# A change to a kernel

A Trainium2 kernel in raw Bass. Each change is traced through the code before it is run; then its result is given, and at the end why.

## The inputs

From the reference program:

~~~python
D_MODEL = 1024
BATCH = 1
SEQ = 128
DEPTH = 2
DEC_BATCH = 1
DEC_SEQ = 512
PAST_LEN = 128
GRID_W = 64
N_MIXERS = 2
N_A_LAYERS = (DEPTH + 1) // 2
N_B_LAYERS = DEPTH // 2
EXPAND = 2
D_INNER = EXPAND * D_MODEL
HYENA_ORDER = 2
FILTER_EMB = 33
FILTER_BANDS = (FILTER_EMB - 1) // 2
FILTER_HIDDEN = 64
DECAY_TARGET = 1e-2
FAST_DECAY_PCT = 0.3
SLOW_DECAY_PCT = 1.5
MIN_DECAY = math.log(DECAY_TARGET) / SLOW_DECAY_PCT
MAX_DECAY = math.log(DECAY_TARGET) / FAST_DECAY_PCT
HEAD_SIZE = 64
N_HEADS = D_INNER // HEAD_SIZE
DECAY_LORA = 64
ICLR_LORA = 64
N_SHIFT_MIX = 6
NORM_EPS = 1e-6
GN_EPS = 64e-5
kernel_name = "hyena_rwkv7_prefix_diffusion_step"
~~~

The reference program's inputs, by name, type and shape:

~~~text
x_prompt: float32 [1, 128, 1024]
x_sample: float32 [1, 512, 1024]
state_rwkv_fwd: float32 [1, 1, 32, 64, 64]
state_rwkv_bwd: float32 [1, 1, 32, 64, 64]
c: float32 [1, 1024]
c_ctx: float32 [1024]
ada_w: float32 [2, 1024, 3072]
ada_b: float32 [2, 3072]
norm_pre: float32 [2, 1024]
norm_post: float32 [2, 1024]
hy_w_in: float32 [1, 1024, 8192]
hy_b_in: float32 [1, 8192]
hy_conv_w: float32 [1, 3, 6144]
hy_conv_b: float32 [1, 6144]
hy_f_w1: float32 [1, 33, 64]
hy_f_b1: float32 [1, 64]
hy_f_w2: float32 [1, 64, 64]
hy_f_b2: float32 [1, 64]
hy_f_w3: float32 [1, 64, 64]
hy_f_b3: float32 [1, 64]
hy_f_freq: float32 [1, 64]
hy_f_w4: float32 [1, 64, 8192]
hy_fft_bias: float32 [1, 2, 2048]
hy_w_out: float32 [1, 2048, 1024]
hy_b_out: float32 [1, 1024]
rw_mu: float32 [1, 6, 1024]
rw_w_r: float32 [1, 1024, 2048]
rw_w_k: float32 [1, 1024, 2048]
rw_w_v: float32 [1, 1024, 2048]
rw_w_z: float32 [1, 1024, 2048]
rw_w0: float32 [1, 2, 2048]
rw_w1: float32 [1, 2, 1024, 64]
rw_w2: float32 [1, 2, 64, 2048]
rw_a0: float32 [1, 2, 2048]
rw_a1: float32 [1, 2, 1024, 64]
rw_a2: float32 [1, 2, 64, 2048]
rw_k_k: float32 [1, 2048]
rw_k_a: float32 [1, 2048]
rw_r_k: float32 [1, 2, 32, 64]
rw_gn_w: float32 [1, 2048]
rw_gn_b: float32 [1, 2048]
rw_w_o: float32 [1, 2048, 1024]
~~~

## The kernel

This version passes the check below. Parts that the changes do not touch are left out, as marked.

~~~python
import concourse.bass as bass
from concourse import mybir
from contextlib import ExitStack
import numpy as np
F32 = mybir.dt.float32
ALU = mybir.AluOpType
ACT = mybir.ActivationFunctionType
MUL, ADD, SUB = ALU.mult, ALU.add, ALU.subtract
P = 128
D = 1024
E = 2048
LS, LP = 512, 128
# ... lines 13 to 20 left out
C = 64
NC = T // C
CS = LS // C
# ... lines 24 to 28 left out
DECAY_MAX = float(np.exp(-0.5))
# ... lines 30 to 42 left out
class Steps:
    def __init__(self, nc, stack, name, marks, by=1):
        self.sem = stack.enter_context(nc.semaphore(name))
# ... lines 46 to 51 left out
    def did(self, ins, label=None):
        ins.then_inc(self.sem, self.by)
        self.n += self.by
        if not self.marks.get("counted"):
            self.marks[self.name, "round"] = max(self.n, self.per())
            if label is not None:
                self.marks[self.name, label] = self.n
        return ins
# ... lines 60 to 65 left out
    def here(self, i=None):
        return self.n if i is None else i * self.per() + (self.per() + self.n)
# ... lines 68 to 79 left out
    def tt(out, a, b, op):
        return nc.vector.tensor_tensor(out, a, b, op)
# ... lines 82 to 84 left out
def modulation(nc, A, G, M):
    mm, stt, ts, tt, act = make_ops(nc)
    ps, tab, col = G["ps"], G["tab"], G["col"]
    with ExitStack() as st:
        sb = lambda n, s: st.enter_context(nc.sbuf_tensor(n, s, F32))
# ... lines 90 to 103 left out
        with nc.Block() as block:
# ... lines 105 to 182 left out
            def _(v):
                def link(ins, label=None):
                    dv_.did(ins, label)
                    v.wait_ge(dv_.sem, dv_.here())
# ... lines 187 to 204 left out
def load_norm(nc, A, G, M, l, hT):
    mm, stt, ts, tt, act = make_ops(nc)
    ps, tab = G["ps"], G["tab"]
    with ExitStack() as st:
        sb = lambda n, s: st.enter_context(nc.sbuf_tensor(f"{n}{l}", s, F32))
# ... lines 210 to 212 left out
        with nc.Block() as block:
# ... lines 214 to 219 left out
            def _(a):
                for j in range(NT):
                    a.wait_ge(sx[j], 16)
                    if j:
                        a.wait_ge(ac_.sem, ac_.here())
# ... lines 225 to 233 left out
            def _(v):
                def link(ins, label=None):
                    dv_.did(ins, label)
                    v.wait_ge(dv_.sem, dv_.here())
# ... lines 238 to 253 left out
def filter_hidden(nc, A, G, M):
    mm, stt, ts, tt, act = make_ops(nc)
# ... lines 256 to 259 left out
    with ExitStack() as st:
        sb = lambda n, s: st.enter_context(nc.sbuf_tensor(n, s, F32))
# ... lines 262 to 267 left out
        with nc.Block() as block:
# ... lines 269 to 283 left out
            def _(v):
                def link(ins, label=None):
                    dv_.did(ins, label)
                    v.wait_ge(dv_.sem, dv_.here())
# ... lines 288 to 302 left out
def hyena_in(nc, A, G, M, hT):
    mm, stt, ts, tt, act = make_ops(nc)
# ... lines 305 to 307 left out
    with ExitStack() as st:
        sb = lambda n, s: st.enter_context(nc.sbuf_tensor(n, s, F32))
# ... lines 310 to 321 left out
        with nc.Block() as block:
# ... lines 323 to 394 left out
            def _(v):
# ... lines 396 to 399 left out
                with v.Fori(0, KE) as i:
                    def link(ins, label=None):
                        dv_.did(ins, label)
                        v.wait_ge(dv_.sem, dv_.here(i))
# ... lines 404 to 419 left out
def hyena_conv(nc, A, G, M):
    mm, stt, ts, tt, act = make_ops(nc)
# ... lines 422 to 428 left out
    with ExitStack() as st:
        sb = lambda n, s: st.enter_context(nc.sbuf_tensor(n, s, F32))
# ... lines 431 to 454 left out
        with nc.Block() as block:
# ... lines 456 to 557 left out
            def _(v):
                dv_.start(v)
                with v.Fori(0, NB) as i:
                    cnt = [0]
                    def link(ins, label=None):
                        dv_.did(ins, label)
                        v.wait_ge(dv_.sem, dv_.here(i))
# ... lines 565 to 655 left out
def out_proj(nc, A, G, M, l, w_dram):
    mm, stt, ts, tt, act = make_ops(nc)
# ... lines 658 to 660 left out
    with ExitStack() as st:
        sb = lambda n, s: st.enter_context(nc.sbuf_tensor(f"{n}{l}", s, F32))
# ... lines 663 to 675 left out
        with nc.Block() as block:
# ... lines 677 to 715 left out
            def _(v):
                def link(ins, label=None):
                    dv_.did(ins, label)
                    v.wait_ge(dv_.sem, dv_.here())
# ... lines 720 to 737 left out
            def _(a):
                for j in range(NT):
                    a.wait_ge(dv_.sem, dv_.now(("oj", 1, j)))
                    if j:
                        a.wait_ge(ac_.sem, ac_.here())
# ... lines 743 to 745 left out
def rwkv_in(nc, A, G, M, hT):
    mm, stt, ts, tt, act = make_ops(nc)
# ... lines 748 to 753 left out
    with ExitStack() as st:
        sb = lambda n, s: st.enter_context(nc.sbuf_tensor(n, s, F32))
# ... lines 756 to 772 left out
        with nc.Block() as block:
# ... lines 774 to 787 left out
            def _(v):
                dv_.start(v)
                def link(ins, label=None):
                    mx.did(ins, label)
                    v.wait_ge(mx.sem, mx.here())
# ... lines 793 to 869 left out
            @block.gpsimd
            def _(po):
                for u in range(U):
                    po.sem_inc(s_f[u], 1)
                for bi, b in enumerate(BIG):
                    with po.Fori(0, ROUNDS) as i:
                        for u in range(U):
                            if b == "z":
                                po.wait_ge(dv_.sem, dv_.now(("z", u), i))
                            else:
                                po.wait_ge(ac_[b].sem, ac_[b].now(("out", u), i))
                            po.dma_start(A["rkvz_d"][bi, bass.ds(i * U * P + u * P, P), :], out[u][:, :]).then_inc(s_o[u], 16)
                        for u in range(U):
                            po.wait_ge(s_o[u], (bi * ROUNDS + i) * 16 + 16)
                            po.sem_inc(s_f[u], 1)
                for u in range(U):
                    po.wait_ge(s_o[u], 16 * ROUNDS * 4)
def rwkv_scan(nc, A, G, M):
    mm, stt, ts, tt, act = make_ops(nc)
    ps, tab, col = G["ps"], G["tab"], G["col"]
    T_ = lambda n: tab[:, TAB[n][0]:TAB[n][1]]
    ident, heads, chunk = T_("ident"), T_("heads"), T_("chunk")
    between = T_("between").rearrange("p (l n) -> p l n", l=LEVELS)
    chosen = T_("chosen").rearrange("p (l n) -> p l n", l=LEVELS)
    HALVES = (slice(0, 64), slice(64, 128))
    NU = 2 * NC
    GROUPS = [slice(4 * g, 4 * g + 4) for g in range(NU // 4)]
    G4 = [(0, 4), (4, 4), (8, 2)]
    SIDES = [slice(d * NC + c0, d * NC + c0 + n) for d in range(2) for c0, n in G4]
    side_of = lambda u: [u < us.stop for us in SIDES].index(True)
    RING = 6
    JOBS = [("V", g, "act") for g in range(3)]
    JOBS += [(n, g, "act") for n in ("tb", "tk", "ta") for g in range(5)]
    JOBS += [(n, g, "dve") for g in range(6) for n in ("Mb", "Mk")]
    JOBS += [("XV", g, "act") for g in range(3)] + [("CT", g, "act") for g in range(3)]
    FILL = {(2, 0): [("XV", 3)], (2, 1): [("XV", 4)]}
    for lv in range(1, LEVELS):
        JOBS += [((n, lv), g, "dve") for g in range(3) for n in "TY"] + [(n, g, "act") for n, g in FILL.get((lv, 0), [])]
        JOBS += [(("Z", lv), g, "dve") for g in range(3)] + [(n, g, "act") for n, g in FILL.get((lv, 1), [])]
    JOBS += [("TX", g, "act") for g in range(5)] + [("TA", g, "act") for g in range(5)]
    BANK = {(n, g): q % RING for q, (n, g, _) in enumerate(JOBS)}
    OWNER = {(n, g): e for n, g, e in JOBS}
    LORAS = [(1, 0), (1, 1), (0, 0), (0, 1)]
    LORA_AT = [(3, 1), (4, 0), (4, 1), (5, 0)]
    unit = lambda d, c: d * NC + c
    CHAINS = [("s", 0, list(range(CS)), 0), ("s", 1, list(range(CS - 1, -1, -1)), 0),
              ("p", 0, list(range(CS, NC)), 0), ("p", 1, list(range(NC - 1, CS - 1, -1)), 2)]
# ... lines 917 to 923 stand in the diff
    with ExitStack() as st:
        sb = lambda n, s: st.enter_context(nc.sbuf_tensor(n, s, F32))
        r, k, v, z = (sb(f"e_{n}", [P, T]) for n in "rkvz")
        pcl, gpc = sb("e_pc", [P, 8]), sb("e_gpc", [P, 2])
        omka = sb("e_omka", [P, 1])
        lw2, la2 = sb("e_w2", [P, P]), sb("e_a2", [P, P])
        two = lambda n: [sb(f"e_{n}{d}", [P, T]) for d in range(2)]
        ld, kd = two("ld"), two("kd")
        decays = sb("e_decays", [P, 2, 2, T])
        e3, e1 = ([decays[:, q, d, :] for d in range(2)] for q in range(2))
# ... lines 934 to 940 stand in the diff
        At, Bt, Kt = (sb(f"e_{n}t", [P, NU, P]) for n in "abk")
        V = sb("e_Vt", [P, NC, P])
        QA, AK = sb("QA", [P, NU, 2, P]), sb("AK", [P, NU, 2, P])
        Q, Arb, Aak, Ark = QA[:, :, 0, :], QA[:, :, 1, :], AK[:, :, 0, :], AK[:, :, 1, :]
        BDv, S_at = Q, Aak
        F = Q[:, NC:NU, :]
        M1, CT, TX = sb("M1", [P, NC, P]), sb("CT", [P, NC, P]), sb("TX", [P, NU, P])
        C_ = M1
        TA = At
        Sd = sb("Sd", [P, 4, P])
        S0, Sfin = sb("S0", [P, 2, P]), sb("Sfin", [P, 2, P])
        st0, stn = sb("st0", [P, 2, P]), sb("stn", [P, 2, P])
        names = ("r", "k", "v", "z", "w2", "a2", "st")
        s_l = {n: st.enter_context(nc.semaphore(f"scan_loaded_{n}")) for n in names}
        s_y = st.enter_context(nc.semaphore("scan_y_stored"))
        s_n = st.enter_context(nc.semaphore("scan_state_stored"))
        s_fy = st.enter_context(nc.semaphore("scan_y_buffer_free"))
        s_fn = st.enter_context(nc.semaphore("scan_state_buffer_free"))
        s_z = st.enter_context(nc.semaphore("scan_cleared"))
        kinds = lambda what: {n: Steps(nc, st, f"scan_{what}_{n}", M) for n in ("pe", "act", "dve")}
        main, prep, post = kinds("main"), kinds("prep"), kinds("post")
        wide = ps[:, 6:8, :].rearrange("p b n -> p (b n)")
        half = lambda a, h: a[HALVES[h], :].rearrange("p (c t) -> p c t", t=C)
        def waits(eng):
            return lambda s, label, i: eng.wait_ge(s.sem, s.now(label, i))
        def rounds(eng, body):
            body(0, False, True)
            with eng.Fori(1, KE - 1) as i:
                body(i, True, True)
            body(KE - 1, True, False)
        def begin(*steps):
            for s in steps:
                s.n = 0
        def skip(eng, s, n):
            eng.sem_inc(s.sem, n)
            s.n += n
        with nc.Block() as block:
            @block.sync
            def _(sp):
                sp.wait_ge(s_z, 6)
                def load_keys(j):
                    ch = bass.ds(j * P, P)
                    rows = A["rkvz_d"]
                    sp.wait_ge(prep["dve"].sem, prep["dve"].before("ar", j))
                    sp.dma_start(k[:, :], rows[1, ch, :]).then_inc(s_l["k"], 16)
                    for n, src, dst in (("w2", "rw_w2", lw2), ("a2", "rw_a2", la2)):
                        sp.dma_start(dst[:, :], A[src][0].rearrange("z r e -> (z r) e")[:, ch]).then_inc(s_l[n], 16)
                def load_rest(j, i=None):
# ... lines 989 to 994 left out
                    for d, src in enumerate(("state_rwkv_fwd", "state_rwkv_bwd")):
                        state = A[src][0, 0].rearrange("h v k -> (h v) k")
                        for h in range(2):
                            sp.dma_start(st0[HALVES[h], d, HALVES[h]], state[bass.ds(j * P + 64 * h, 64), :]).then_inc(s_l["st"], 16)
                def body(i, has_post, has_prep):
                    if has_prep:
# ... lines 1001 to 1004 left out
                    if has_prep:
# ... lines 1006 to 1010 left out
            def _(po):
                for a in (BDar[:, :, :, :].rearrange("p c q n -> p (c q n)"), BDb[:, :, :].rearrange("p c n -> p (c n)"),
                          BDk[:, :, :].rearrange("p c n -> p (c n)"), st0[:, :, :].rearrange("p c n -> p (c n)"),
# ... lines 1014 to 1022 left out
                def body(i, has_post, has_prep):
# ... lines 1024 to 1026 left out
                    for d, n in enumerate(("new_state_fwd", "new_state_bwd")):
                        rows = A[n][0, 0].rearrange("h v k -> (h v) k")
                        for h in range(2):
                            po.dma_start(rows[bass.ds(i * P + 64 * h, 64), :], stn[HALVES[h], d, HALVES[h]]).then_inc(s_n, 16)
# ... lines 1031 to 1036 left out
            @block.tensor
            def _(pe):
                wait = waits(pe)
                for s in (main, prep, post):
                    s["pe"].start(pe)
                pe.wait_ge(s_z, 6)
                def lora(q, d, j):
                    w_, lo = ((lw2, "wlo"), (la2, "alo"))[q]
                    mm(wide[:, 0:LS], w_[HALVES[d], :], G[lo][HALVES[d], 0:LS])
                    prep["pe"].did(mm(wide[:, LS:T], w_[HALVES[d], :], G[lo][HALVES[d], LS:T]), ("lora", q, d))
                def norms(j):
                    wait(prep["act"], "kk2", j)
                    mm(wide[:, 0:LS], heads, e2[1][:, 0:LS])
                    prep["pe"].did(mm(wide[:, LS:T], heads, e2[1][:, LS:T]), "ss")
                def states(j):
                    wait(prep["act"], "norm", j)
                    pe.wait_ge(s_l["st"], j * 64 + 64)
                    for d in range(2):
                        last = nc.tensor.transpose(ps[:, 6, d * P:(d + 1) * P], st0[:, d, :], ident)
                    prep["pe"].did(last, "S0")
                def head_sum(src, label):
                    mm(wide[:, 0:LS], heads, src[:, 0:LS])
                    post["pe"].did(mm(wide[:, LS:T], heads, src[:, LS:T]), label)
                def body(i, has_post, has_prep):
                    j = i + 1
                    D_ = lambda label: wait(main["dve"], label, i)
                    A_ = lambda label: wait(main["act"], label, i)
                    def last_of(waits):
                        for e in ("dve", "act"):
                            labels = [label for owner, label in waits if owner == e]
                            if labels:
                                wait(main[e], max(labels, key=main[e].mark), i)
                    def job(n, g, units, fill, after=()):
                        after = list(after)
                        q = JOBS.index((n, g, OWNER[n, g]))
                        if q == 0:
                            pe.wait_ge(main["dve"].sem, main["dve"].before("O", i))
                            pe.wait_ge(main["act"].sem, main["act"].before("stn", i))
                        elif q >= RING:
                            pn, pg, owner = JOBS[q - RING]
                            after.append((owner, (pn, pg)))
                        last_of(after)
                        width = P
                        for c, u in enumerate(range(units.start, units.stop)):
                            last = fill(ps[:, BANK[n, g], c * width:(c + 1) * width], u)
                        main["pe"].did(last, (n, g))
                    wait(prep["act"], "BDv", i)
# ... lines 1084 to 1090 stand in the diff
                    both = lambda u: decays[:, :, u // NC, u % NC * C:(u % NC + 1) * C]
                    for g, us in enumerate(SIDES):
                        job("Mb", g, us, lambda out, u: mm(out, BDb[:, u, :], both(u)))
                        job("Mk", g, us, lambda out, u: mm(out, BDk[:, u, :], both(u)))
                    def scores_v(g):
                        job("XV", g, GROUPS[g], lambda out, u: mm(out, Aak[:, u, :], V[:, u % NC, :]),
                            (("act", ("V", 2)), ("dve", ("Mk", side_of(4 * g + 3)))))
                    for g in range(3):
                        scores_v(g)
                    chunks = [slice(c0, c0 + n) for c0, n in G4]
                    for g, cs in enumerate(chunks):
                        job("CT", g, cs, lambda out, c: nc.tensor.transpose(out, C_[:, c, :], ident), (("dve", ("C", g)),))
                    def fill(lv, part):
                        for n, g in FILL.get((lv, part), []):
                            scores_v(g)
                        if (lv, part) == (1, 1):
                            if has_post:
                                wait(prep["act"], "S0", i)
                                head_sum(o, "mean")
                            else:
                                skip(pe, post["pe"], 2)
                        if (lv, part) == (2, 1) and has_post:
                            wait(post["act"], "sq", i)
                            head_sum(osq, "var")
                        if (lv, part) in LORA_AT and has_prep:
                            n = LORA_AT.index((lv, part))
                            if n:
                                wait(prep["act"], ("lora", *LORAS[n - 1]), j)
                            else:
                                if has_post:
                                    wait(post["dve"], "varv", i)
                                else:
                                    wait(prep["act"], "S0", i)
                                pe.wait_ge(s_l["w2"], j * 16 + 16)
                                pe.wait_ge(s_l["a2"], j * 16 + 16)
                            lora(*LORAS[n], j)
                    for lv in range(1, LEVELS):
                        for g, cs in enumerate(chunks):
                            job(("T", lv), g, cs, lambda out, c: nc.tensor.transpose(out, F[:, c, :], ident),
                                (("dve", "F0" if lv == 1 else (("Z", lv - 1), g)),))
                            job(("Y", lv), g, cs, lambda out, c: mm(out, CT[:, c, :], M1[:, c, :]),
                                (("dve", ("M1", lv, g)), ("act", ("CT", g))))
                        fill(lv, 0)
                        for g, cs in enumerate(chunks):
                            job(("Z", lv), g, cs, lambda out, c: mm(out, M2T[:, c, :], Y[:, c, :]),
                                (("dve", (("T", lv), g)), ("dve", (("Y", lv), g))))
                        fill(lv, 1)
                    for g, us in enumerate(GROUPS):
                        job("TX", g, us, lambda out, u: mm(out, Q[:, u, :], TX[:, u, :]), (("dve", ("Q", g)), ("act", ("XV", g))))
                    if has_prep:
# ... lines 1141 to 1145 left out
                    if has_prep:
# ... lines 1147 to 1172 left out
                    for n, chains in enumerate(STEPS):
# ... lines 1174 to 1183 left out
                        o_terms(2 * n, O_QUOTA)
# ... lines 1185 to 1191 left out
                        o_terms(2 * n + 1, O_QUOTA)
# ... lines 1193 to 1196 left out
                    if has_prep:
# ... lines 1198 to 1205 left out
                norms(0)
                states(0)
                def counted(i, has_post, has_prep):
                    begin(main["pe"], post["pe"], prep["pe"])
                    body(i, has_post, has_prep)
                rounds(pe, counted)
                begin(post["pe"])
                pe.wait_ge(main["dve"].sem, main["dve"].now("O", KE - 1))
                head_sum(o, "mean")
                wait(post["act"], "sq", KE)
                head_sum(osq, "var")
            @block.scalar
            def _(a):
                wait = waits(a)
                for s in (main, prep, post):
                    s["act"].start(a)
                flat = lambda x: x.rearrange("p c n -> p (c n)")
                def sigmoid(q, d, j):
                    wait(prep["pe"], ("lora", q, d), j)
                    wait(prep["dve"], "pcl", j)
                    dst = (ld, kd)[q][d]
                    prep["act"].did(act(dst[:, :], wide[:, 0:T], ACT.Sigmoid, bias=pcl[:, 2 * q + d:2 * q + d + 1]), ("lora", q, d))
                def norm(j):
                    wait(prep["pe"], "ss", j)
                    wait(post["dve"], "bonus_in", j - 1)
                    prep["act"].did(act(kr[:, :], wide[:, 0:T], ACT.Sqrt), "norm")
                def scaled_keys(j):
                    wait(prep["dve"], "pcl", j)
                    a.wait_ge(s_l["k"], j * 16 + 16)
                    prep["act"].did(act(kk[:, :], k[:, :], ACT.Copy, scale=pcl[:, 4:5]), "kx")
                    prep["act"].did(act(e2[1][:, :], k[:, :], ACT.Square, scale=pcl[:, 4:5]), "kk2")
                def exps(j):
                    for d in range(2):
                        wait(prep["dve"], ("c", d), j)
                        prep["act"].did(act(e2[d][:, :], e1[d][:, :], ACT.Exp, scale=DECAY_MAX))
                        prep["act"].did(act(e3[d][:, :], e3[d][:, :], ACT.Exp, scale=-DECAY_MAX))
                        a.wait_ge(prep["act"].sem, prep["act"].here(j))
                        prep["act"].did(act(e1[d][:, :], e1[d][:, :], ACT.Exp, scale=-DECAY_MAX), ("exp", d))
                def values(j):
                    a.wait_ge(s_l["v"], j * 16 + 16)
                    for h in range(2):
                        prep["act"].did(act(BDv[HALVES[h], 0:NC, HALVES[h]], half(v, h), ACT.Copy), "BDv")
                def expand(label, dst, src, after, j):
                    for d in range(2):
                        wait(prep["dve"], (after, d), j)
                        us = slice(d * NC, (d + 1) * NC)
# ... lines 1252 to 1259 stand in the diff
                def states(j):
                    wait(prep["pe"], "S0", j)
                    prep["act"].did(act(flat(S0[:, :, :]), ps[:, 6, 0:2 * P], ACT.Copy), "S0")
                def body(i, has_post, has_prep):
                    begin(main["act"], post["act"], prep["act"])
                    j = i + 1
                    def take(n, g, dst):
                        wait(main["pe"], (n, g), i)
                        size = dst.shape[1] * P
                        main["act"].did(act(dst, ps[:, BANK[n, g], 0:size].rearrange("p (c n) -> p c n", n=P), ACT.Copy), (n, g))
                    for g, (c0, n) in enumerate(G4):
                        take("V", g, V[:, c0:c0 + n, :])
                    for n, dst in (("tb", Bt), ("tk", Kt), ("ta", At)):
                        for g, us in enumerate(GROUPS):
                            take(n, g, dst[:, us, :])
                    for g in range(3):
                        take("XV", g, TX[:, GROUPS[g], :])
                    for g, (c0, n) in enumerate(G4):
                        take("CT", g, CT[:, c0:c0 + n, :])
                    if has_prep:
                        scaled_keys(j)
                    if not has_post:
                        skip(a, post["act"], 2)
                    for lv in range(1, LEVELS):
                        for part in range(2):
                            for n, g in FILL.get((lv, part), []):
                                take(n, g, TX[:, GROUPS[g], :])
                            if has_post and (lv, part) == (1, 1):
                                wait(post["dve"], "oc", i)
                                post["act"].did(act(osq[:, :], o[:, :], ACT.Square), "sq")
                            if has_post and (lv, part) == (2, 1):
                                wait(post["dve"], "varv", i)
                                post["act"].did(act(ostd[:, :], ostd[:, :], ACT.Sqrt), "gstd")
                            if has_prep and (lv, part) in LORA_AT:
                                sigmoid(*LORAS[LORA_AT.index((lv, part))], j)
                    for g, us in enumerate(GROUPS):
                        take("TX", g, TX[:, us, :])
                    for g, us in enumerate(GROUPS):
                        take("TA", g, TA[:, us, :])
                    if has_prep:
                        norm(j)
                        exps(j)
                        values(j)
                        blocks(j)
                    wait(main["pe"], "stn", i)
                    a.wait_ge(s_fn, i + 1)
                    main["act"].did(act(flat(stn[:, :, :]), ps[:, 5, 0:2 * P], ACT.Copy), "stn")
                    if has_prep:
# ... lines 1308 to 1319 left out
                rounds(a, body)
                begin(post["act"])
                wait(post["dve"], "oc", KE)
                post["act"].did(act(osq[:, :], o[:, :], ACT.Square), "sq")
                wait(post["dve"], "varv", KE)
                post["act"].did(act(ostd[:, :], ostd[:, :], ACT.Sqrt), "gstd")
            @block.vector
            def _(v_):
                wait = waits(v_)
                for s in (main, prep, post):
                    s["dve"].start(v_)
                w0a0 = col[:, 2, 96:128].rearrange("p (q k) -> p q k", k=KE)
                rest = col[:, 3, :].rearrange("p (q k) -> p q k", k=KE)
                vec = nc.vector
                column = lambda a, j: a[:, :, bass.ds(j, 1)].rearrange("p s o -> p (s o)")
                v_.wait_ge(s_z, 6)
                def linker(s, i):
                    def link(ins, label=None):
                        s["dve"].did(ins, label)
                        v_.wait_ge(s["dve"].sem, s["dve"].here(i))
                    return link
                def columns(j):
                    link = linker(prep, j)
                    prep["dve"].did(vec.tensor_copy(pcl[:, 0:2], column(w0a0, j)))
                    link(vec.tensor_copy(pcl[:, 2:8], column(rest[:, 0:6, :], j)), "pcl")
                    prep["dve"].did(ts(omka[:, :], pcl[:, 5:6], -1.0, 1.0, MUL, ADD))
                def sums(j, d):
                    link = linker(prep, j)
                    wait(prep["act"], ("lora", 0, d), j)
                    link(vec.tensor_tensor_scan(e1[d][:, :], chunk, ld[d][:, :], 0.0, MUL, ADD))
                    if d == 0:
                        link(tt(e3[d][:, :], e1[d][:, :], ld[d][:, :], SUB), ("c", d))
                    else:
                        c3 = e1[d][:, :].rearrange("p (c t) -> p c t", t=C)
                        tot = c3[:, :, C - 1:C].to_broadcast([P, NC, C])
                        link(tt(e3[d][:, :].rearrange("p (c t) -> p c t", t=C), tot, c3, SUB))
                        link(tt(e1[d][:, :], e3[d][:, :], ld[d][:, :], ADD), ("c", d))
                def keys(j):
                    wait(prep["act"], "norm", j)
                    link = linker(prep, j)
                    link(ts(kr[:, :], kr[:, :], 1e-12, None, ALU.max))
                    for q in range(4):
                        cols = slice(q * T // 4, (q + 1) * T // 4)
                        prep["dve"].did(vec.reciprocal(kr[:, cols], kr[:, cols]))
                        yield
                    v_.wait_ge(prep["dve"].sem, prep["dve"].here(j))
                    link(tt(kk[:, :], kk[:, :], kr[:, :], MUL), "kk")
# ... lines 1367 to 1374 stand in the diff
                    link(tt(ld[d][:, :], kk[:, :], kd[d][:, :], MUL))
                    yield
                    link(ts(kd[d][:, :], kd[d][:, :], pcl[:, 5:6], omka[:, :], MUL, ADD))
                    v_.wait_ge(s_l["k"], j * 16 + 16)
                    link(tt(kd[d][:, :], kd[d][:, :], k[:, :], MUL), "kd")
                    yield
                    if d == 0:
                        link(ts(kr[:, :], kd[d][:, :], pcl[:, 6:7], None, MUL))
# ... lines 1383 to 1401 stand in the diff
                    wait(post["pe"], "mean", i)
                    post["dve"].did(vec.tensor_copy(gpc[:, :], column(rest[:, 6:8, :], i - 1)))
                    link(stt(o[:, :], wide[:, 0:T], -1.0 / 64, o[:, :], MUL, ADD), "oc")
                def norm_var(i):
                    wait(post["pe"], "var", i)
                    post["dve"].did(ts(ostd[:, :], wide[:, 0:T], 1.0 / 64, GN_EPS, MUL, ADD), "varv")
                def norm_rstd(i, part):
                    wait(post["act"], "gstd", i)
                    cols = slice(part * T // 2, (part + 1) * T // 2)
                    post["dve"].did(vec.reciprocal(ostd[:, cols], ostd[:, cols]))
                def norm_scale(i):
                    link = linker(post, i)
                    v_.wait_ge(post["dve"].sem, post["dve"].here(i))
                    link(tt(o[:, :], o[:, :], ostd[:, :], MUL))
                    link(ts(o[:, :], o[:, :], gpc[:, 0:1], gpc[:, 1:2], MUL, ADD))
                def norm_out(i):
                    linker(post, i)(tt(o[:, :], o[:, :], bon[:, :], ADD))
                    v_.wait_ge(s_l["z"], i * 16)
                    post["dve"].did(tt(o[:, :], o[:, :], z[:, :], MUL), "y")
                def post_steps(lv, part, i):
                    for at, step in {(1, 1): norm_mean, (2, 1): norm_var, (3, 0): lambda i: norm_rstd(i, 0),
                                     (3, 1): lambda i: norm_rstd(i, 1), (4, 0): norm_scale, (5, 0): norm_out}.items():
                        if at == (lv, part):
                            step(i)
                def body(i, has_post, has_prep):
                    begin(main["dve"], post["dve"], prep["dve"])
                    j = i + 1
                    md = main["dve"]
                    link = linker(main, i)
                    def wide_mask(m, n):
                        return m.rearrange("p (o n) -> p o n", o=1).to_broadcast([P, n, m.shape[1]])
                    def take_scores(n, g, us):
                        wait(main["pe"], (n, g), i)
                        cnt = us.stop - us.start
                        mask = T_(("mk_f", "mk_b")[us.start // NC]).rearrange("p (q n) -> p q n", q=2)
                        for h in range(2):
                            hh = HALVES[h]
                            src = ps[hh, BANK[n, g], 0:cnt * P].rearrange("p (c q t) -> p c q t", c=cnt, q=2)
                            m = mask[hh, :, hh].rearrange("p (o q) t -> p o q t", o=1).to_broadcast([C, cnt, 2, C])
                            md.did(tt({"Mb": QA, "Mk": AK}[n][hh, us, :, hh], src, m, MUL), (n, g))
                    def product(n, g):
                        wait(main["pe"], (n, g), i)
                        c0, cnt = G4[g]
                        return slice(c0, c0 + cnt), ps[:, BANK[n, g], 0:cnt * P].rearrange("p (c n) -> p c n", c=cnt)
                    def choose(lv, g):
                        cs = slice(G4[g][0], G4[g][0] + G4[g][1])
                        md.did(tt(M1[:, cs, :], F[:, cs, :], wide_mask(chosen[:, lv, :], G4[g][1]), MUL), ("M1", lv, g))
# ... lines 1449 to 1451 left out
                    v_.wait_ge(md.sem, md.here(i))
                    groups = [slice(c0, c0 + n) for c0, n in G4]
                    for g, cs in enumerate(groups):
                        md.did(tt(C_[:, cs, :], Q[:, cs, :], F[:, cs, :], ADD), ("C", g))
                    for g, cs in enumerate(groups):
                        v_.wait_ge(md.sem, md.now(("C", g), i))
                        md.did(tt(F[:, cs, :], C_[:, cs, :], wide_mask(between[:, 0, :], cs.stop - cs.start), MUL), ("F", g))
                    for g, cs in enumerate(groups):
                        v_.wait_ge(md.sem, md.now(("F", g), i))
                        md.did(tt(F[:, cs, :], F[:, cs, :], wide_mask(ident, cs.stop - cs.start), ADD), "F0")
                    v_.wait_ge(md.sem, md.here(i))
# ... lines 1463 to 1465 left out
                    if has_prep:
                        columns(j)
                    for lv in range(1, LEVELS):
# ... lines 1469 to 1475 left out
                        for g in range(3):
                            cs, src = product(("Z", lv), g)
                            md.did(tt(F[:, cs, :], F[:, cs, :], src, ADD), (("Z", lv), g))
                            if lv < LEVELS - 1 and g:
                                v_.wait_ge(md.sem, md.now((("Z", lv), g - 1), i))
                                choose(lv + 1, g - 1)
                        v_.wait_ge(md.sem, md.here(i))
                        if lv < LEVELS - 1:
                            choose(lv + 1, 2)
                        if has_post:
                            post_steps(lv, 1, i)
                        if lv == 5:
                            if not has_post:
                                skip(v_, post["dve"], POST_STEPS)
                            post["dve"].did(tt(bon[:, :], kr[:, :], r[:, :], MUL), "bonus_in")
                    for d in range(2):
                        for g, (c0, cnt) in enumerate(G4):
                            us = slice(d * NC + c0, d * NC + c0 + cnt)
                            md.did(tt(Q[:, us, :], F[:, c0:c0 + cnt, :], wide_mask(T_(("mk_f", "mk_b")[d])[:, P:2 * P], cnt), MUL),
                                   ("Q", us.stop // 4 - 1))
                    wait(post["pe"], "bonus", i)
                    linker(post, i)(tt(bon[:, :], wide[:, 0:T], v[:, :], MUL), "bonus")
                    if has_prep:
                        sums(j, 0)
                        sums(j, 1)
                    later = key_steps(j) if has_prep else iter(())
                    wait(main["act"], ("TX", 4), i)
                    for n, chains in enumerate(STEPS):
                        slot = {(s, d): q for q, (s, d, m, cs) in enumerate(chains)}
                        for s, d, m, cs in chains:
                            u = unit(d, cs[m])
                            if (m == 0 and s == "p") or (s == "s" and m == CS - 1):
                                continue
                            if m == 0:
                                wait(prep["act"], "S0", i)
                            state = S0[:, d, :] if m == 0 else S_at[:, u, :]
                            md.did(ts(Sd[:, slot[s, d], :], state, pcd[:, u:u + 1], None, MUL))
                        for s, d, m, cs in chains:
                            u = unit(d, cs[m])
                            if not has_u(s, m):
                                continue
                            wait(main["pe"], [("U", s2, d2, m2) for s2, d2, m2, _ in chains if has_u(s2, m2)][-1], i)
                            md.did(tt(TX[:, u, :], place(ps, UB[s, d]), TX[:, u, :], ADD), ("U", s, d, m))
                        for s, d, m, cs in chains:
                            u = unit(d, cs[m])
                            if s == "s" and m == CS - 1:
                                continue
                            wait(main["pe"], [("S", s2, d2, m2) for s2, d2, m2, _ in chains
                                              if has_s(s2, m2) and SB[s2, d2][0] == SB[s, d][0]][-1], i)
                            nxt = S_at[:, unit(d, cs[m + 1]), :] if m + 1 < len(cs) else Sfin[:, d, :]
                            if m == 0 and s == "p":
                                link(ts(nxt, place(ps, SB[s, d]), pcd[:, u:u + 1], None, MUL), ("S", s, d, m))
                            else:
                                link(stt(nxt, place(ps, SB[s, d]), pcd[:, u:u + 1], Sd[:, slot[s, d], :], MUL, ADD), ("S", s, d, m))
                        next(later, None)
                        next(later, None)
# ... lines 1532 to 1538 stand in the diff
                        for h in range(2):
                            dst = o[HALVES[h], c0 * C:(c0 + n) * C].rearrange("p (c t) -> p c t", t=C)
                            src = ps[HALVES[h], g, 0:n * P].rearrange("p (c t) -> p c t", c=n)[:, :, HALVES[h]]
                            md.did(vec.tensor_copy(dst, src), "O")
                POST_STEPS = 9
                columns(0)
                sums(0, 0)
# ... lines 1546 to 1552 stand in the diff
                norm_var(KE)
                norm_rstd(KE, 0)
                norm_rstd(KE, 1)
                norm_scale(KE)
                norm_out(KE)
def rwkv(nc, A, G, M):
    with ExitStack() as st:
        for n in ("wlo", "alo"):
            G[n] = st.enter_context(nc.sbuf_tensor(n, [P, T], F32))
        with nc.sbuf_tensor("hT1", [P, KD, T], F32) as hT:
            load_norm(nc, A, G, M, 1, hT)
            rwkv_in(nc, A, G, M, hT)
        rwkv_scan(nc, A, G, M)
def program(nc, A, M):
    with ExitStack() as st:
        G = {}
        G["ps"] = st.enter_context(nc.psum_tensor("ps", [P, 8, 512], F32))
        for n, s in (("tab", [P, TAB_N]), ("col", [P, 4, P]), ("fcol", [HID, 4]),
                     ("scl", [P, 2, KD, 2]), ("shf", [P, 2, KD, 2])):
            G[n] = st.enter_context(nc.sbuf_tensor(n, s, F32))
        modulation(nc, A, G, M)
        with ExitStack() as s1:
            G["hid"] = s1.enter_context(nc.sbuf_tensor("hid", [HID, T], F32))
            filter_hidden(nc, A, G, M)
            with nc.sbuf_tensor("hT0", [P, KD, T], F32) as hT:
                load_norm(nc, A, G, M, 0, hT)
                hyena_in(nc, A, G, M, hT)
            hyena_conv(nc, A, G, M)
        out_proj(nc, A, G, M, 0, A["hy_w_out"])
        if STAGE == 1:
            return
        rwkv(nc, A, G, M)
        out_proj(nc, A, G, M, 1, A["rw_w_o"])
def constants():
    f = np.float32
    tab = np.zeros((P, TAB_N), np.float64)
    put = lambda n, a: tab.__setitem__((slice(0, a.shape[0]), slice(*TAB[n])), a)
    r = np.arange(P)
    row, c = r[:, None], r[None, :]
    same = row // 64 == c // 64
    put("ident", np.eye(P))
    put("heads", same.astype(f))
    for d, less in (("f", row < c), ("b", row > c)):
        put(f"mk_{d}", np.concatenate([same & less, same & (less | (row == c))], 1).astype(f))
    levels = range(LEVELS)
    put("between", np.concatenate([((row >> (l + 1)) == (c >> (l + 1))) & ((row >> l) != (c >> l)) for l in levels], 1).astype(f))
    put("chosen", np.concatenate([((row >> l) == (c >> l)) & np.where((row >> l) % 2 == 1, row <= c, row >= c) for l in levels], 1).astype(f))
    put("chunk", np.tile((np.arange(T) % C != 0).astype(f), (P, 1)))
# ... lines 1601 to 1605 left out
    for L in (LS, LP):
# ... lines 1607 to 1610 left out
        decay.append(np.exp(-t * deltas))
# ... lines 1612 to 1637 left out
def kernel(**inputs):
    import concourse.bacc as bacc
    from concourse.bass_utils import run_bass_kernel_spmd
# ... lines 1641 to 1650 left out
~~~

## The check

Each version is built for the chip and then run in the instruction-level simulator with its race detector on. The run must end, and the outputs must be finite and agree with the reference within bounds. A version can fail by a data race, a semaphore race, a deadlock, NaN or inf, wrong values, a read of memory that it has not written, or a refusal by the build. The simulator fills memory that was never written with NaN and refuses most reads of bytes that still belong to an earlier tile. The race detector takes semaphore waits and drains, with what follows from them, as order. Queue order serves between TensorE's matmuls and transposes, except in the row-tile case below; on another engine it does not order a compute instruction's write after an earlier compute instruction's read, whatever the distance. It also counts as data races, when nothing orders them, two engines on one PSUM bank and 32-partition quadrant, reads included; two matmuls from different row tiles of one tiling mode into one bank and quadrant; and two Pool instructions in which different Q7 cores both read or both write the same 16 partitions, the cores being counted from each operand's start partition. A wait on an engine's compute instruction covers its earlier compute instructions. Most reads of SBUF or PSUM bytes last written under another tensor's name are refused, padding included.

## Change 1, to the kernel above

~~~diff
--- before.py
+++ after.py
@@ -917,7 +917,7 @@
     UB = {("s", 0): (3, 0), ("s", 1): (3, 1), ("p", 0): (3, 2), ("p", 1): (3, 2)}
     SB = {("s", 0): (4, 0), ("s", 1): (5, 0), ("p", 0): (5, 1), ("p", 1): (5, 1)}
     place = lambda ps, at: ps[:, at[0], at[1] * P:(at[1] + 1) * P]
-    O_QUOTA = 4
+    O_QUOTA = 3
     has_u = lambda s, m: not (s == "p" and m == 0)
     has_s = lambda s, m: not (s == "s" and m == CS - 1)
     STEPS = [[(s, d, n - at, cs) for s, d, cs, at in CHAINS if 0 <= n - at < len(cs)] for n in range(CS)]
@@ -934,7 +934,7 @@
         e2 = two("e2")
         kk, kr, bon, o = (sb(f"e_{n}", [P, T]) for n in ("kk", "kr", "bon", "o"))
         osq, ostd = e3
-        pcd = sb("e_pcd", [P, NU])
+        pcd, pcd_next = sb("e_pcd", [P, NU]), sb("e_pcd_next", [P, NU])
         BDar = sb("BDar", [P, NU, 2, P])
         BDb, BDk = sb("BDb", [P, NU, P]), sb("BDk", [P, NU, P])
         M2T, Y = BDk[:, 0:NC, :], BDk[:, NC:NU, :]
@@ -1084,7 +1084,7 @@
                     for g, (c0, n) in enumerate(G4):
                         job("V", g, slice(c0, c0 + n), lambda out, u: nc.tensor.transpose(out, BDv[:, u, :], ident))
                     for n, src in (("tb", BDb[:, :, :]), ("tk", BDk[:, :, :]), ("ta", BDar[:, :, 0, :])):
-                        wait(prep["act"], {"tb": "BDb", "tk": "BDk", "ta": "BDa"}[n], i)
+                        wait(prep["dve" if n == "tk" else "act"], {"tb": "BDb", "tk": "BDk", "ta": "BDa"}[n], i)
                         for g, us in enumerate(GROUPS):
                             job(n, g, us, lambda out, u, src=src: nc.tensor.transpose(out, src[:, u, :], ident))
                     wait(prep["dve"], "ar", i)
@@ -1252,8 +1252,7 @@
                         for h in range(2):
                             prep["act"].did(act(dst[HALVES[h], us, HALVES[h]], src(d, h), ACT.Copy), label)
                 def blocks(j):
-                    expand("BDb", BDb, lambda d, h: half(ld[d], h), "bk", j)
-                    expand("BDk", BDk, lambda d, h: half(kd[d], h), "bk", j)
+                    expand("BDb", BDb, lambda d, h: half(ld[d], h), "b", j)
                     expand("BDa", BDar[:, :, 0, :], lambda d, h: half(e3[d], h), "a", j)
                 def blocks_r(j):
                     expand("BDr", BDar[:, :, 1, :], lambda d, h: half(e1[d], h), "r", j)
@@ -1367,8 +1366,10 @@
                     yield
                 def key_steps(j):
                     yield from keys(j)
-                    yield from key_dir(j, 0)
-                    yield from key_dir(j, 1)
+                    for d in range(2):
+                        yield from key_dir(j, d)
+                        yield from tilde_bk(j, d)
+                    yield from tilde_ar(j)
                 def key_dir(j, d):
                     link = linker(prep, j)
                     wait(prep["act"], ("lora", 1, d), j)
@@ -1383,19 +1384,27 @@
                     else:
                         link(stt(kr[:, :], kd[d][:, :], pcl[:, 7:8], kr[:, :], MUL, ADD))
                     yield
-                def tilde(j):
+                def tilde_bk(j, d):
+                    wait(prep["act"], ("exp", d), j)
+                    end = e1[d][:, :].rearrange("p (c t) -> p c t", t=C)[:, :, (C - 1 if d == 0 else 0)]
+                    prep["dve"].did(vec.tensor_copy(pcd_next[:, d * NC:(d + 1) * NC], end), "end")
+                    prep["dve"].did(tt(ld[d][:, :], ld[d][:, :], e2[d][:, :], MUL), ("b", d))
+                    yield
+                    for h in range(2):
+                        prep["dve"].did(tt(BDk[HALVES[h], d * NC:(d + 1) * NC, HALVES[h]], half(kd[d], h), half(e2[d], h), MUL), "BDk")
+                        yield
+                def ends(j):
+                    wait(prep["dve"], "end", j)
+                    linker(prep, j)(vec.tensor_copy(pcd[:, :], pcd_next[:, :]))
+                def tilde_ar(j):
                     v_.wait_ge(s_l["r"], j * 16 + 16)
                     for d in range(2):
-                        wait(prep["act"], ("exp", d), j)
-                        end = e1[d][:, :].rearrange("p (c t) -> p c t", t=C)[:, :, (C - 1 if d == 0 else 0)]
-                        prep["dve"].did(vec.tensor_copy(pcd[:, d * NC:(d + 1) * NC], end))
-                        prep["dve"].did(tt(ld[d][:, :], ld[d][:, :], e2[d][:, :], MUL))
-                        prep["dve"].did(tt(kd[d][:, :], kd[d][:, :], e2[d][:, :], MUL), ("bk", d))
-                    for d in range(2):
                         prep["dve"].did(stt(e3[d][:, :], kk[:, :], -1.0, e3[d][:, :], MUL, MUL), ("a", d))
-                    wait(prep["dve"], ("bk", 1), j)
+                        yield
+                    wait(prep["dve"], "end", j)
                     for d in range(2):
                         prep["dve"].did(tt(e1[d][:, :], r[:, :], e1[d][:, :], MUL), ("r", d))
+                        yield
                     prep["dve"].note("ar")
                 def norm_mean(i):
                     link = linker(post, i)
@@ -1532,7 +1541,7 @@
                     for _ in later:
                         pass
                     if has_prep:
-                        tilde(j)
+                        ends(j)
                     v_.wait_ge(s_fy, i + 1)
                     for g, (c0, n) in enumerate(G4):
                         wait(main["pe"], ("O", g), i)
@@ -1546,7 +1555,7 @@
                 sums(0, 1)
                 for _ in key_steps(0):
                     pass
-                tilde(0)
+                ends(0)
                 rounds(v_, body)
                 begin(post["dve"])
                 norm_mean(KE)
~~~

### Trace

1. Hunks in order.
   - `O_QUOTA` goes from 4 to 3: output terms on PE, PSUM banks 0 to 2.
   - `pcd_next` is added: [128, 20] F32, 80 bytes per partition.
   - PE's wait before the `tk` transposes moves from `prep["act"]` to `prep["dve"]`, label "BDk".
   - ACT's `blocks` loses the BDk expansion, and BDb now waits on ("b", d).
   - `key_steps` chains `key_dir`, `tilde_bk` per direction, then `tilde_ar`.
   - `tilde` is split: `tilde_bk` writes `pcd_next`, `ld` and BDk; `ends` copies to `pcd`; `tilde_ar` writes e3 and e1.
   - `tilde(j)` and `tilde(0)` become `ends`.

2. Where do the new steps run? Yields are counted: `keys` gives 4 plus 1 = 5, `key_dir` 3, `tilde_bk` 1 + 2 = 3. That makes 5 + 2·6 = 17 before `tilde_ar`. `STEPS` has CS = 512/64 = 8 trips with two `next(later, None)` each, so 16 resumes. They end at the first half of BDk for d = 1. The 17th resume and all of `tilde_ar` run in `for _ in later`, after `STEPS`. `tilde_bk(j, 0)` begins on the 9th resume, in trip n = 4, and `tilde_bk(j, 1)` on the 15th, in n = 7.

3. `pcd` is read as a scalar in trips 0 to 6 of round i. Could round j's ends overwrite it early? The early write goes to `pcd_next`; `pcd` is written only by `ends(j)`, after the drain. The last readers are the S updates of n = 6 (at n = 7 both "s" chains have m = CS - 1 and skip, and the "p" chains ended at n = 3). Each S update is a `link`, which waits for its completion and so covers the unlinked `Sd` products before it. The write after read is ordered without relying on queue order.

4. `pcd_next` itself: both `did(..., "end")` copies precede `wait(prep["dve"], "end", j)` in `ends`, and the mark is the later one, d = 1. All 20 columns are written before the read. The next write of `pcd_next`, a round later, follows the copy's linked wait. In the prologue `ends(0)` fills `pcd` before `rounds`.

5. BDk is shared with `M2T, Y = BDk[:, 0:NC, :], BDk[:, NC:NU, :]`. DVE now writes it in n = 5 (d = 0) and at n = 7 and the drain (d = 1), whereas ACT wrote it after `STEPS`. Does PE still read it? Its printed readers are the `tk` transposes, the Mk matmuls and the Z matmuls with M2T and Y. DVE takes every Z through `product(("Z", lv), g)`, which waits on `main["pe"]`, including the last level, g = 2. A wait on that PE instruction covers PE's earlier ones, so all three readers are finished. The old M2T and Y writes were waited for by the Z jobs, so the write after write also has a path. The chain and output matmuls are in left-out lines; the printed operands of that stage (TA, Bt, Kt, V, TX, Ark, Arb, S_at) are other buffers.

6. The opposite direction: round i's PE reads BDk after `wait(prep["dve"], "BDk", i)`. Four `did` calls share that label and the mark keeps the last, so both directions and halves are covered. Mk comes later on the same PE stream. DVE's next M2T writes come after taking Mk, hence after `tk`.

7. Contents and zeros. Only `BDk[HALVES[h], us, HALVES[h]]` is written, as before: the same quadrants. Shapes are [64, 10, 64] for output and for `half(kd[d], h)`, `half(e2[d], h)`. Starts are partition 0 or 64 for both inputs and the output, which is legal on VectorE; the Trainium skill's VectorE page asks two SBUF inputs to start in the same quadrant, and they do. Pool's clear is ordered by `v_.wait_ge(s_z, 6)`. The value is kd·e2, what the removed in-place product followed by a copy gave. `kd` stays unscaled afterwards; the printed readers after that point do not use it.

8. Reads feeding `tilde_bk`. `ld[d]` and `kd[d]` were written with `link`. e2 and e1 come from ACT's `("exp", d)`, a label set on e1 after the e2 write on the same engine, so the wait covers both. For d = 0, ACT may still be working on direction 1; those are other bytes. `key_dir(j, 1)` touches kk, ld[1], kd[1] and kr, none scaled by `tilde_bk(j, 0)`.

9. Next writers of those sources. `sigmoid` overwrites ld and kd, `scaled_keys` overwrites e2[1]; both wait on "pcl" of the next round, later on DVE than all BDk products. `exps` waits on ("c", d), later still. ACT's own reads of `ld` are followed by PE's `tb` wait and ACT's take of `tb`, which close that path.

10. BDb may now be written by ACT while `STEPS` runs. Its readers are `tb` and Mb; ACT has already waited for TX and TA from PE, which are later PE jobs. The d = 1 slice behaves alike.

11. `tilde_ar`: e3 writes follow both exp waits and `kk` is linked. e1 is overwritten after `wait(prep["dve"], "end", j)`, which orders the strided end reads first. PE's reads of `decays` in Mb and Mk were taken long before. `note("ar")` follows the e1 products, and PE still waits on "ar" before Mb.

12. Deadlock? The first `next(later)` waits for "norm", and `exps` follows it on ACT, waiting on DVE only for ("c", d), already issued by `sums`. So the exp wait needs nothing later on DVE. The r-load wait sits in the drain, by step 2 the place where `tilde` had it. `load_rest`'s waits are left out, but that position is unchanged. ACT then finds "b" and "a" in its own order, so no cycle appears.

13. Counts: prologue and rounds issue prep instructions in one order (`columns`, `sums`, `key_steps`, `ends`), so marks agree. A use of ("bk", d) in left-out lines cannot be seen; none is printed.

14. `O_QUOTA`: if each of 10 chunks has three terms in two directions there are 60, against 16·3 = 48 slots. A remainder would need a flush, in left-out lines. With 4 the slots were 64, but terms that depend on the last trip's U cannot be ready early either, so a flush is plausible. DVE's O copies wait on ("O", g).

15. Space: scan buffers, with `wlo` and `alo`, come to 196,608 bytes. The known tables (LEVELS taken as 6) are 11,776, `col` 2,048 and small tensors about 396, total 210,828 before the new 80. Against about 212,800 about 1,900 remain, less table entries that are not printed. The total cannot be closed; growth is 80 bytes.

16. Weighing: no printed line gives a fault. The riskiest access is DVE's BDk write over M2T and Y during `STEPS`, closed by the `product(("Z", lv), g)` waits. Residual doubt lies in the left-out O flush and the narrow space. The forecast is that the version passes.

Verdict before the run: it passes the check (chance of passing: 86 in 100).

### Result

The version passed the check.

## Why change 1 passed

A near version failed with a data race:

~~~text
RaceCondition: Single-core race (core 0)
READ(e_pcd_next) without proper synchronization with prior op WRITE(e_pcd_next) which is DVE instruction #944, but this READ is only synchronized with DVE instructions through #941.
Prior Instruction I-6779 : DVE TensorCopy wait:S[scan_prep_act]>=69 out=[dt.float32@e_pcd_next_set+10:[[20, 128], [1, 10]]] in=[dt.float32@e_decays_set+1920:[[2560, 128], [64, 10]]]  update:S[scan_prep_dve]++1
Current Instruction I-6782 : DVE TensorCopy out=[dt.float32@e_pcd_set:[[20, 128], [1, 20]]] in=[dt.float32@e_pcd_next_set:[[20, 128], [1, 20]]]  update:S[scan_main_dve]++1
~~~

From that version to this one:

~~~diff
--- before.py
+++ after.py
@@ -1394,4 +1394,7 @@
                         prep["dve"].did(tt(BDk[HALVES[h], d * NC:(d + 1) * NC, HALVES[h]], half(kd[d], h), half(e2[d], h), MUL), "BDk")
                         yield
+                def ends(j):
+                    wait(prep["dve"], "end", j)
+                    linker(prep, j)(vec.tensor_copy(pcd[:, :], pcd_next[:, :]))
                 def tilde_ar(j):
                     v_.wait_ge(s_l["r"], j * 16 + 16)
@@ -1536,7 +1539,8 @@
                         next(later, None)
                         next(later, None)
-                    link(vec.tensor_copy(pcd[:, :], pcd_next[:, :]))
                     for _ in later:
                         pass
+                    if has_prep:
+                        ends(j)
                     v_.wait_ge(s_fy, i + 1)
                     for g, (c0, n) in enumerate(G4):
@@ -1552,6 +1556,5 @@
                 for _ in key_steps(0):
                     pass
-                v_.wait_ge(prep["dve"].sem, prep["dve"].here(0))
-                vec.tensor_copy(pcd[:, :], pcd_next[:, :])
+                ends(0)
                 rounds(v_, body)
                 begin(post["dve"])
~~~

The easiest break was the new copy `pcd_next` to `pcd`. The 16 resumes in `STEPS` end after the first BDk half for d = 1, so the d = 1 `"end"` write is still recent on VectorE.

The near version issued `link(vec.tensor_copy(pcd[:, :], pcd_next[:, :]))` at that point. `link` waits after its own copy, and on `main`, while `"end"` counts on `prep`. The message fits the code: I-6779 writes columns 10 to 19 and I-6782 reads all 20. The two ids between fit the `ld` product and the first BDk half. The read was ordered only through #941, the write is #944.

In this version `wait(prep["dve"], "end", j)` precedes the copy. `did` keeps a label's last count, so the d = 1 write is covered. Overwriting `pcd` is safe too: the S updates of n = 6, its last readers, are linked.

The deciding rule, that issue order on VectorE does not order a read after a write, is shown by the message. The Trainium skill's VectorE page also says that the DRAIN does not make this safe, though in its measurement one intervening operation removed the stale read. The near version on a chip: not run.

The trace in hindsight. The forecast was right. Step 4 decided it: the `"end"` wait, at the later mark, covers both writes. Step 3 closed the opposite hazard, and step 2's count agrees with the near version's ids.

Step 5 is false in "writes it in n = 5 (d = 0)": those halves run on resumes 10 and 11, so in n = 4 and n = 5. Its closure by the Z waits still holds, since every Z precedes `STEPS`.

Step 14 rested on left-out lines for a flush, and step 15 took LEVELS as 6. The pass settles that the outputs are right with a quota of 3 and that the space suffices.

To carry over. When steps of a generator are spread over a loop and a later VectorE copy gathers their results, count the resumes to find how recent the last write is, and check that a wait that covers this write, or an explicit drain, stands between it and the copy.
